# A change to a kernel

A Trainium2 kernel in raw Bass. Each change is traced through the code before it is run; then its result is given, and at the end why.

## The inputs

From the reference program:

~~~python
D_MODEL = 1024
BATCH = 1
SEQ = 1024
DEPTH = 1
DEC_BATCH = 8
DEC_SEQ = 8
PAST_LEN = 2048
PAGE_SIZE = 128
HEAD_DIM = 64
N_ATT_HEADS = 12
ATT_WIDTH = N_ATT_HEADS * HEAD_DIM
CONV_WIDTH = D_MODEL - ATT_WIDTH
MIX_WIDTH = ATT_WIDTH + CONV_WIDTH
CONV_K = 31
DILATED_BRANCHES = ((128, 1), (512, 4), (2048, 16))
MAX_WINDOW = 2048
N_BUCKETS = 32
MAX_EXACT = N_BUCKETS // 2
MAX_DISTANCE = 2048
N_MEM = 256
X_HEADS = 4
X_HEAD_DIM = D_MODEL // X_HEADS
D_FF = -(-(8 * D_MODEL) // (3 * 256)) * 256
EPS = 1e-6
ATT_SCALE = HEAD_DIM ** -0.5
X_SCALE = X_HEAD_DIM ** -0.5
kernel_name = 'hybrid_dilated_conformer_decoder_step'
_drawn_inputs = setup_inputs
def setup_inputs(seed: int = 0) -> dict:
    key = jax.random.key(seed)
    ks = jax.random.split(key, 32)
    f32 = jnp.float32
    buf_len = min(MAX_WINDOW, PAST_LEN)
    def nrm(k, shape, scale=1.0):
        return jax.random.normal(k, shape, f32) * scale
    def gain(k, shape):
        return 1.0 + 0.05 * jax.random.normal(k, shape, f32)
    return {
        'x_prompt': nrm(ks[0], (BATCH, SEQ, D_MODEL)),
        'x_sample': nrm(ks[1], (DEC_BATCH, DEC_SEQ, D_MODEL)),
        'mem_prompt': nrm(ks[2], (BATCH, N_MEM, D_MODEL)),
        'cache_win_k': nrm(ks[3], (DEPTH, DEC_BATCH, buf_len, N_ATT_HEADS, HEAD_DIM)),
        'cache_win_v': nrm(ks[4], (DEPTH, DEC_BATCH, buf_len, N_ATT_HEADS, HEAD_DIM)),
        'cache_conv': nrm(ks[5], (DEPTH, DEC_BATCH, CONV_K - 1, CONV_WIDTH), 0.5),
        'cache_mem_k': nrm(ks[6], (DEPTH, DEC_BATCH, N_MEM, X_HEADS, X_HEAD_DIM)),
        'cache_mem_v': nrm(ks[7], (DEPTH, DEC_BATCH, N_MEM, X_HEADS, X_HEAD_DIM)),
        'rpb_table': nrm(ks[8], (N_BUCKETS, N_ATT_HEADS), 0.5),
        'norm_mix_g': gain(ks[9], (DEPTH, D_MODEL)),
        'w_in': nrm(ks[10], (DEPTH, D_MODEL, 3 * ATT_WIDTH + 2 * CONV_WIDTH), D_MODEL ** -0.5),
        'conv_w': nrm(ks[11], (DEPTH, CONV_K, CONV_WIDTH), CONV_K ** -0.5),
        'conv_b': nrm(ks[12], (DEPTH, CONV_WIDTH), 0.02),
        'conv_ln_g': gain(ks[13], (DEPTH, CONV_WIDTH)),
        'conv_ln_b': nrm(ks[14], (DEPTH, CONV_WIDTH), 0.02),
        'w_out': nrm(ks[15], (DEPTH, MIX_WIDTH, D_MODEL), MIX_WIDTH ** -0.5),
        'norm_x_g': gain(ks[16], (DEPTH, D_MODEL)),
        'norm_mem_g': gain(ks[17], (DEPTH, D_MODEL)),
        'w_xq': nrm(ks[18], (DEPTH, D_MODEL, X_HEADS * X_HEAD_DIM), D_MODEL ** -0.5),
        'w_xk': nrm(ks[19], (DEPTH, D_MODEL, X_HEADS * X_HEAD_DIM), D_MODEL ** -0.5),
        'w_xv': nrm(ks[20], (DEPTH, D_MODEL, X_HEADS * X_HEAD_DIM), D_MODEL ** -0.5),
        'w_xo': nrm(ks[21], (DEPTH, X_HEADS * X_HEAD_DIM, D_MODEL), (X_HEADS * X_HEAD_DIM) ** -0.5),
        'norm_ffn_g': gain(ks[22], (DEPTH, D_MODEL)),
        'w_ffn_gate': nrm(ks[23], (DEPTH, D_MODEL, D_FF), D_MODEL ** -0.5),
        'w_ffn_up': nrm(ks[24], (DEPTH, D_MODEL, D_FF), D_MODEL ** -0.5),
        'w_ffn_down': nrm(ks[25], (DEPTH, D_FF, D_MODEL), D_FF ** -0.5),
        'norm_final_g': gain(ks[26], (D_MODEL,)),
    }
def setup_inputs(seed=0):
    import zlib
    import numpy as np
    out = dict(_drawn_inputs(seed))
    spreads = {}
    factors = {'conv_b': 4.631, 'conv_ln_g': 2.787, 'conv_ln_b': 8.0, 'norm_x_g': 8.0}
    for name, (base, spread) in spreads.items():
        noise = np.random.default_rng([zlib.crc32(name.encode()), seed]).standard_normal(out[name].shape)
        drawn = base * np.exp(spread * noise) if base else spread * noise
        out[name] = __import__('jax').numpy.asarray(drawn.astype(out[name].dtype))
    for name, factor in factors.items():
        out[name] = (out[name] * factor).astype(out[name].dtype)
    return out
~~~

## The kernel

This version passes the check below. Parts that the changes do not touch are left out, as marked.

~~~python
import math
from contextlib import ExitStack
import numpy as np
import concourse.bass as bass
from concourse import mybir
F32 = mybir.dt.float32
F32R = mybir.dt.float32r
ALU = mybir.AluOpType
ACT = mybir.ActivationFunctionType
AX = mybir.AxisListType
P = 128
D = 1024
KC = D // P
TP = 1024
NB, NI = 8, 8
TS = NB * NI
T = TP + TS
QT = TP // P
# ... lines 19 to 21 left out
HD, NH = 64, 12
AW = HD * NH
CW = D - AW
# ... lines 25 to 27 left out
NM = 256
XH, XD = 4, 256
FF = 2816
FC = FF // P
# ... lines 32 to 48 left out
    use = n // 2 + 1
# ... lines 50 to 65 left out
def layer_step(nc, A):
    ctx = ExitStack()
    with ctx:
        def sem(name):
            return ctx.enter_context(nc.semaphore(name))
        def sb(name, shape, dt=F32, where=ctx):
            return where.enter_context(nc.sbuf_tensor(name, shape, dt))
        bank = [ctx.enter_context(nc.psum_tensor(f"bank{i}", [P, 512], F32)) for i in range(8)]
# ... lines 74 to 77 left out
        ident = sb("ident", [P, P])
# ... lines 79 to 147 left out
        g_hi = sb("g_hi", [P, KC, T], F32R, s3)
        g_lo = sb("g_lo", [P, KC, T], F32R, s3)
# ... lines 150 to 153 left out
        def norm_tools(where, tag):
            return dict(sq=[sb(f"sq{i}{tag}", [P, T], where=where) for i in range(2)],
                        acc=sb(f"acc{tag}", [P, T], where=where),
                        tmp=[sb(f"tmp{i}{tag}", [P, T], where=where) for i in range(2)],
# ... lines 158 to 160 left out
        tools_x = norm_tools(s3a, "x")
        mn = sb("mn", [P, 2, D], where=s3a)
        m_hi = sb("m_hi", [P, KC, NM], F32R, s3a)
        m_lo = sb("m_lo", [P, KC, NM], F32R, s3a)
        m_kv = [[sb(f"m_kv{i}{e}", [P, NM], where=s3a) for i in range(2)] for e in range(2)]
# ... lines 166 to 171 stand in the diff
        s3c = ExitStack()
        qx = sb("qx", [P, KC, TP], where=s3c)
        xp = [sb(f"xp{i}", [P, NM], where=s3c) for i in range(2)]
        xp_T = [sb(f"xp_T{i}", [P, 2, 512], where=s3c) for i in range(2)]
        xmx = sb("xmx", [P, 2], where=s3c)
        xm = sb("xm", [P, 2], where=s3c)
        xrs = sb("xrs", [P, 2], where=s3c)
# ... lines 179 to 194 stand in the diff
        s4 = ExitStack()
        tools_f = norm_tools(s4, "f")
        act_hi = sb("act_hi", [P, 2, T], F32R, s4)
# ... lines 198 to 206 stand in the diff
        N_XO = N_XQ + KC
        N_FFN = N_XO + KC
# ... lines 209 to 219 left out
        x_loaded = [sem(f"x_loaded{i}") for i in range(2)]
# ... lines 221 to 226 left out
        tick = sem("tick")
# ... lines 228 to 255 left out
        stored = sem("stored")
# ... lines 257 to 277 left out
        xr_turned = sem("xr_turned")
# ... lines 279 to 286 left out
        n_diag = sem("n_diag")
        n_bc = sem("n_bc")
# ... lines 289 to 295 stand in the diff
        m_hi_done = sem("m_hi_done")
        m_lo_done = sem("m_lo_done")
# ... lines 298 to 304 left out
        xs_ready = sem("xs_ready")
# ... lines 306 to 308 left out
        xt_turned = sem("xt_turned")
        xt_done = sem("xt_done")
# ... lines 311 to 325 stand in the diff
        f_gated = sem("f_gated")
        f_hi = sem("f_hi")
        f_lo = sem("f_lo")
        d_ready = sem("d_ready")
        d_added = sem("d_added")
# ... lines 331 to 337 stand in the diff
            return (UNITS[s][1] + 1) * P
        def proj_products(slot, rhs_hi, rhs_lo, groups, banks, chunks=KC):
# ... lines 340 to 351 left out
        for which, last in ((0, 2), (1, 5)):
# ... lines 353 to 361 left out
        def _(sp_):
            def hold(s, value):
                sp_.wait_ge(s, value)
                sp_.sem_inc(tick, 1)
# ... lines 366 to 374 left out
            sp_.dma_start(x_nat[0][:, :], x_p[0:P, :]).then_inc(x_loaded[0], 16)
            sp_.dma_start(g_mix[:, :], A["norm_mix_g"].partition_broadcast(P)).then_inc(gmix_loaded, 16)
            sp_.dma_start(x_nat[1][:, :], x_p[P:2 * P, :]).then_inc(x_loaded[1], 16)
# ... lines 378 to 441 left out
            for b in range(NB):
                sp_.dma_start(A["out_sk"][b, BUF - NI:BUF, :], ks_nat[b * NI:(b + 1) * NI, :]).then_inc(stored, 16)
                sp_.dma_start(A["out_sv"][b, BUF - NI:BUF, :], vs_nat[b * NI:(b + 1) * NI, :]).then_inc(stored, 16)
# ... lines 445 to 448 left out
            def load_tiles(dst, src, row0, t0, t1, arrived):
                for t in range(t0, min(t1, FAR)):
                    part = src[bass.ds(row0 + 256 * t, 256), :].rearrange("(j r) c -> j r c", r=16)[:, 0:8, :]
                    sp_.dma_start(dst[:, t, :], part).then_inc(arrived, 16)
                near = max(t0, FAR)
                if t1 > near:
                    sp_.dma_start(dst[:, near:t1, :],
                                  src[bass.ds(row0 + NEAR0 + (near - FAR) * P, (t1 - near) * P), :]
                                  .rearrange("(t p) c -> p t c", p=P)).then_inc(arrived, 16)
# ... lines 458 to 478 left out
            for h in range(NH):
                sp_.dma_start(d_strip[h * NI:(h + 1) * NI, :],
                              bass.AP(tensor=A["g_scratch"].tensor, offset=h * GL + ZERO - 7,
                                      ap=[[1, NI], [1, BUF + NI]])).then_inc(strip_s, 16)
            load_batch(1, 1)
            with sp_.Fori(0, NB // 2 - 1) as i:
                for p in range(2):
                    load_batch(2 * i + (2 + p), p)
# ... lines 487 to 499 stand in the diff
                sp_.dma_start(w_raw[slot][:, :].rearrange("p (k c) -> p k c", c=P), src)\
                   .then_inc(w_loaded[slot], 16)
            with sp_.Fori(1, KC // 2) as i:
                for c in range(2):
                    load_w_at(N_OUT + c, i, 2, A["w_out"][:, bass.ds((2 * i + c) * P, P)]
# ... lines 505 to 510 left out
            with sp_.Fori(1, KC) as i:
                load_mem_w(i)
            with sp_.Fori(0, KC // 2) as i:
                for c in range(2):
                    load_w_at(N_XQ + c, i, 2, A["w_xq"][:, bass.ds((2 * i + c) * P, P)]
                              .rearrange("(k p) c -> p k c", p=P))
            sp_.wait_ge(m_kv_done, 2 * KC + 2)
# ... lines 518 to 539 stand in the diff
                              .rearrange("(k p) c -> p k c", p=P))
            def load_gate_up(n, i, row_i):
                for k, name in enumerate(("w_ffn_gate", "w_ffn_up") * 2):
                    if i is None:
                        load_w(n + k, w_cols(A[name], (k // 2) * P))
                    else:
                        load_w_at(n + k, i, 6, A[name][:, bass.ds((2 * i + (2 + k // 2)) * P, P)]
                                  .rearrange("(k p) c -> p k c", p=P))
                        copy_rows(i, k)
            def load_down(n, i):
                for k in range(2):
                    if i is None:
                        src = A["w_ffn_down"][(FC - 2) * P:FC * P, k * 512:(k + 1) * 512]
                        slot, use = weight_turn(n + k)
                        sp_.wait_ge(w_ready[slot], use - 1)
                    else:
                        src = A["w_ffn_down"][bass.ds(i * (2 * P), 2 * P), k * 512:(k + 1) * 512]
                        slot, use = weight_turn(n + k, i, 6)
                        hold(w_ready[slot], use - 1)
                    sp_.dma_start(w_raw[slot][:, :].rearrange("p (k c) -> p k c", c=512),
                                  src.rearrange("(k p) c -> p k c", p=P)).then_inc(w_loaded[slot], 16)
# ... lines 561 to 566 left out
            def copy_rows(i, k):
                if not copying[0]:
                    return
                src, dst = ((ck_rows, ok_rows), (cv_rows, ov_rows))[k // 3]
                row0 = i * BUF + (k % 3) * third
                sp_.dma_start(dst[bass.ds(row0, third), :], src[bass.ds(row0 + NI, third), :])\
                   .then_inc(stored, 16)
# ... lines 574 to 578 left out
            with sp_.Fori(NB, FFT - 1) as i:
                load_gate_up(N_FFN + 4, i, None)
                load_down(N_FFN + 8, i)
            load_down(N_FFN + 6 * FFT - 2, None)
            for t in range(QT + 1):
# ... lines 584 to 597 stand in the diff
            pool.memset(ones[:, :], 1.0).then_inc(pool_step, 1)
            pool.memset(eps[:, :], EPS).then_inc(pool_step, 1)
            pool.memset(vec_nat[:, :], 0.0).then_inc(pool_step, 1)
            pool.wait_ge(pool_step, 1)
            pool.affine_select(out=ident[:, :], in_=ident[:, :], compare_op=ALU.not_equal, fill=1.0, base=0,
                               pattern=[[-1, P]], channel_multiplier=1).then_inc(pool_step, 1)
            pool.memset(q_blk[:, :, :, :], 0.0).then_inc(pool_step, 1)
            def split(slot, use, first=False, behind=0):
                pool.wait_ge(w_loaded[slot], 16 * use)
                if not first:
                    pool.wait_ge(w_used[slot], use - 1)
                    pool.sem_inc(tick, 1)
                pool.tensor_copy(w_hi[slot][:, :], w_raw[slot][:, :]).then_inc(w_hi_done, 1)
                pool.wait_ge(w_hi_done, 2 * use + (slot - 1 - behind))
                pool.tensor_tensor(w_lo[slot][:, :], w_raw[slot][:, :], w_hi[slot][:, :].bitcast(F32),
                                   ALU.subtract).then_inc(w_ready[slot], 1)
# ... lines 614 to 618 left out
            with pool.Fori(N_MEM // 2 + 1, N_XQ // 2 + 1) as use:
                for slot in range(2):
                    pool.wait_ge(mw_hi, 2 * use + (slot - 1 - N_MEM))
                    pool.tensor_tensor(w_lo[slot][:, :], w_raw[slot][:, :], w_hi[slot][:, :].bitcast(F32),
                                       ALU.subtract).then_inc(w_ready[slot], 1)
# ... lines 624 to 627 left out
        def _(pe):
# ... lines 629 to 632 left out
            pe.transpose(bank[7][:, 128:152], gain_nat[:, :], ident[0:24, 0:24]).then_inc(vec_turned, 1)
# ... lines 634 to 639 left out
            for t in range(QT + 1):
                rows = P if t < QT else TS
# ... lines 642 to 701 left out
            def scores(pair, s):
                hh, qb = UNITS[s]
                half = slice(HD * hh, HD * hh + HD)
# ... lines 705 to 837 left out
            def back(b0, i=None, alone=False):
                p = b0 % 2
                pe.wait_ge(sx_done, b_at(b0, i, 1, 1))
                for j, (t0, t1) in enumerate(((0, 5), (5, 10), (10, 11))):
                    if j == 0 and b0 > 0:
                        pe.wait_ge(so_done, b_at(b0, i, 4, 0))
                    if j and not alone:
                        pe.wait_ge(sr_done, b_at(b0, i, 3, 3 + j))
                        if j == 2:
                            pe.sem_inc(tick, 1)
# ... lines 848 to 870 left out
            turn_out(NB - 2)
            back(NB - 1, alone=True)
            turn_out(NB - 1)
# ... lines 874 to 886 stand in the diff
                prods = [proj_products(s, *rhs, groups, banks[s]) for s in range(2)]
                ng = len(groups)
                with pe.Fori(0, turns) as i:
# ... lines 890 to 962 left out
            for v in range(XU + 3):
                if v < XU:
# ... lines 965 to 970 left out
                    last.then_inc(xs_ready, 1)
# ... lines 972 to 980 left out
                if v >= 3 and (v - 3) % 4 == 3:
# ... lines 982 to 985 left out
                    for c in range(2):
                        if hf >= 2:
                            pe.wait_ge(xv_lo, 2 * (hf - 2) + c + 1)
                        for m in range(2):
                            last = pe.matmul(bank[4 + 2 * (hf % 2) + c][:, :],
                                             mv_nat[:, m, h * XD + c * P:h * XD + (c + 1) * P],
# ... lines 992 to 1043 stand in the diff
            norm_factors(tools_f, 1)
            pe.wait_ge(n_lo, 3 * KC)
            ffn_prods = [[proj_products(s, g_hi, g_lo, GROUPS, bank[3 * s:3 * s + 3]) for s in range(2)]]
# ... lines 1047 to 1097 left out
        def _(act):
            act.wait_ge(pool_step, 5)
            for t in range(QT + 1):
                p, rows = t % 2, (P if t < QT else TS)
# ... lines 1102 to 1104 left out
                act.activation(x_sc[p][0:rows, :], x_nat[p][0:rows, :], ACT.Square,
                               accum_out=ssq[0:rows, p:p + 1]).then_inc(x_rms, 1)
                act.wait_ge(x_rms, 2 * t + 1)
                act.activation(rms[0:rows, p:p + 1], ssq[0:rows, p:p + 1], ACT.Sqrt, bias=eps[0:rows, 0:1],
                               scale=1.0 / D).then_inc(x_rms, 1)
                for tt in ([t - 1] if t else []) + ([t] if t == QT else []):
                    n = P if tt < QT else TS
                    for j in range(2):
                        act.wait_ge(x_turned, 2 * tt + j + 1)
                        src = bank[3 + 2 * (tt % 2) + j][:, :].rearrange("p (k n) -> p k n", k=4)[:, :, 0:n]
# ... lines 1115 to 1135 left out
            def attend(pair):
                for s in range(SLOTS):
# ... lines 1138 to 1147 left out
                    if s < 16:
# ... lines 1149 to 1152 left out
                        act.activation(sp[s % 2][:, 0:n], sp[s % 2][:, 0:n], ACT.Exp,
                                       bias=nmax[:, s % 2:s % 2 + 1],
                                       accum_out=rsum[:, s % 2:s % 2 + 1]).then_inc(ex_done, 1)
# ... lines 1156 to 1163 left out
            for g, (t0, n) in enumerate(GROUPS):
                act.wait_ge(ln_sums, 3 + g + 1)
                act.activation(ln_sd[:, t0:t0 + n], bank[3 + g][:, 0:n], ACT.Sqrt, bias=eps[:, 0:1],
                               scale=1.0 / CW).then_inc(ln_act, 1)
            for c in range(2):
                for g, (t0, n) in enumerate(GROUPS):
                    act.wait_ge(ln_step, 10 + 3 * c + g + 1)
                    act.activation(ln_sq[:, c, t0:t0 + n], y_conv[:, c, t0:t0 + n], ACT.Identity,
                                   bias=half_vec[:, c, 1:2], scale=half_vec[:, c, 0:1]).then_inc(ln_act, 1)
# ... lines 1173 to 1182 left out
            def softmax(b0, i=None):
                p = b0 % 2
                act.wait_ge(snm_done, s_at(b0, i, 2, 2))
                act.activation(srow[p][:, :], srow[p][:, :], ACT.Exp, bias=snm[:, p:p + 1],
                               accum_out=srs[:, p:p + 1]).then_inc(sx_done, 1)
# ... lines 1188 to 1224 left out
            for t in range(2):
                if t:
                    act.wait_ge(m_step, 2 * t)
                act.activation(tools_x["tmp"][0][:, 0:D], mn[:, t, :], ACT.Square,
                               accum_out=m_ssq[:, t:t + 1]).then_inc(m_step, 1)
# ... lines 1230 to 1239 left out
            def root(tools, turn):
                act.wait_ge(n_sum, turn + 1)
                for a, z, n in ((0, QT, P), (QT, QT + 1, TS)):
                    act.activation(tools["rms"][0:n, a:z], bank[7][0:n, a:z], ACT.Sqrt, bias=eps[0:n, 0:1],
                                   scale=1.0 / D).then_inc(n_rms, 1)
            def hi_part(tools, turn, k):
                    act.wait_ge(n_tmp, 3 * (KC * turn + k + 1))
                    act.activation(g_hi[:, k, :], tools["tmp"][k % 2][:, :], ACT.Copy).then_inc(n_hi, 1)
            squares(tools_x, 0)
            for t in range(2):
                for j in range(2):
                    act.wait_ge(m_turned, 2 * t + j + 1)
                    act.activation(m_hi[:, 4 * j:4 * j + 4, t * P:(t + 1) * P],
                                   (bank[0], bank[1], bank[2], bank[6])[2 * t + j][:, :]
                                   .rearrange("p (k n) -> p k n", k=4), ACT.Copy).then_inc(m_hi_done, 1)
            def mem_w_hi(n):
# ... lines 1256 to 1258 left out
                act.activation(w_hi[slot][:, :], w_raw[slot][:, :], ACT.Copy).then_inc(mw_hi, 1)
# ... lines 1260 to 1266 left out
            for c in range(KC):
                for kv in range(2):
# ... lines 1269 to 1272 left out
                    act.activation(m_kv[c % 2][kv][:, :], bank[kv][:, 0:NM], ACT.Copy).then_inc(m_read, 1)
# ... lines 1274 to 1279 left out
            for v in range(XH * QT + 4):
                if v < XH * QT:
# ... lines 1282 to 1285 left out
                    act.activation(xp[v % 2][:, :], bank[v % 2][:, 0:NM], ACT.Exp, bias=xmx[:, v % 2:v % 2 + 1],
                                   accum_out=xrs[:, v % 2:v % 2 + 1]).then_inc(xe_done, 1)
                if 2 <= v < XH * QT + 2:
# ... lines 1289 to 1293 left out
                    act.activation(xp_T[hf % 2][:, :, (u % 4) * P:(u % 4 + 1) * P],
                                   bank[2 + u % 2][:, 0:NM].rearrange("p (m n) -> p m n", m=2), ACT.Copy)\
                       .then_inc(xt_done, 1)
                if v >= 4 and (v - 4) % 4 == 3:
                    hf = (v - 4) // 4
                    for c in range(2):
                        act.wait_ge(xv_ready, 2 * hf + c + 1)
# ... lines 1301 to 1328 stand in the diff
                hi_part(tools_f, 1, k)
            def tanhs(n, i=None):
# ... lines 1331 to 1345 left out
            def act_hi_parts(i=None):
                if i is not None:
                    act.wait_ge(d_added, 24 * i + 26)
                for ch in range(2):
                    act.wait_ge(f_gated, 3 * ch + 3 if i is None else 6 * i + (6 + 3 * ch + 3))
                    act.activation(act_hi[:, ch, :], gated[:, ch, :], ACT.Copy).then_inc(f_hi, 1)
# ... lines 1352 to 1356 left out
            for k in range(KC):
# ... lines 1358 to 1360 left out
                act.activation(tools_f["sq"][k % 2][:, :], xT[:, k, :], ACT.Square).then_inc(r_squared, 1)
                act.wait_ge(r_squared, 2 * KC + k + 1)
                act.activation(xT[:, k, :], xT[:, k, :], ACT.Copy, scale=gains[:, 2 * KC + k:2 * KC + k + 1])\
                   .then_inc(y_scaled, 1)
            root(tools_f, 2)
# ... lines 1366 to 1376 stand in the diff
        def _(dve):
            def tab(ins):
# ... lines 1379 to 1415 left out
            def lo_part(t):
                n = P if t < QT else TS
                for j in range(2):
                    dve.wait_ge(hi_done, 2 * t + j + 1)
                    src = bank[3 + 2 * (t % 2) + j][:, :].rearrange("p (k n) -> p k n", k=4)[:, :, 0:n]
                    dve.tensor_tensor(h_lo[:, 4 * j:4 * j + 4, t * P:t * P + n], src,
                                      h_hi[:, 4 * j:4 * j + 4, t * P:t * P + n].bitcast(F32),
                                      ALU.subtract).then_inc(lo_done, 1)
            for t in range(QT + 1):
                p, rows = t % 2, (P if t < QT else TS)
                dve.wait_ge(x_rms, 2 * t + 2)
                dve.reciprocal(rinv[0:rows, p:p + 1], rms[0:rows, p:p + 1]).then_inc(x_rinv, 1)
# ... lines 1428 to 1455 left out
            def read_qkv(pair, m):
# ... lines 1457 to 1463 left out
                src = bank[g][:, 0:w]
# ... lines 1465 to 1473 left out
                else:
                    dve.tensor_scalar(q_T[pair.slot][:, t0:TP], src[:, 0:LAST_P], HD ** -0.5, None, ALU.mult)
                    for hh in range(2):
                        half = slice(HD * hh, HD * hh + HD)
# ... lines 1478 to 1481 left out
            def read_kv(pair, j):
# ... lines 1483 to 1489 left out
                dst, new = (v_nat[pair.slot], vs_nat) if j < 3 else (k_nat, ks_nat)
# ... lines 1491 to 1716 left out
                        dve.tensor_tensor(tools["acc"][:, :], tools["acc"][:, :], tools["sq"][s][:, :], ALU.add)\
# ... lines 1718 to 1735 left out
                    dve.scalar_tensor_tensor(out=x if turn == 2 else tools["tmp"][k % 2][:, t0:t0 + n], in0=x,
                                             scalar=gains[:, KC * turn + k:KC * turn + k + 1],
                                             in1=bank[3 + g][:, 0:n],
                                             op0=ALU.mult, op1=ALU.mult).then_inc(n_tmp, 1)
            def norm_lo(tools, turn, k):
                dve.wait_ge(n_hi, KC * (turn + 1) + k + 1)
                dve.tensor_tensor(g_lo[:, k, :], tools["tmp"][k % 2][:, :], g_hi[:, k, :].bitcast(F32),
                                  ALU.subtract).then_inc(n_lo, 1)
# ... lines 1744 to 1770 left out
            dve.sem_inc(m_kv_done, 2)
# ... lines 1772 to 1779 left out
            dve.sem_inc(xq_done, 6)
            with dve.Fori(0, KC // 2) as i:
                for s in range(2):
                    slot, use = weight_turn(N_XQ + s, i, 2)
                    for g, (t0, n) in enumerate(GROUPS):
# ... lines 1785 to 1791 left out
                        dve.tensor_scalar(qx[:, 2 * i + s, t0:t1], bank[3 * s + g][:, 0:t1 - t0], XD ** -0.5, None,
                                          ALU.mult).then_inc(xq_done, 1)
            for v in range(XH * QT + 5):
                if v < XH * QT:
                    dve.wait_ge(xs_ready, v + 1)
# ... lines 1797 to 1801 left out
                if 1 <= v < XH * QT + 1:
# ... lines 1803 to 1805 left out
                    dve.reciprocal(xrr[:, at], xrs[:, at]).then_inc(xn_done, 1)
                    dve.wait_ge(xn_done, 2 * u + 1)
                    dve.tensor_scalar(xp[u % 2][:, :], xp[u % 2][:, :], xrr[:, at], None, ALU.mult)\
                       .then_inc(xn_done, 1)
                if v >= 5 and (v - 5) % 4 == 3:
                    hf = (v - 5) // 4
                    for c in range(2):
                        dve.wait_ge(xv_hi, 2 * hf + c + 1)
# ... lines 1814 to 1849 stand in the diff
            for k in range(KC):
# ... lines 1851 to 1854 left out
            def gate(n, i=None):
                base = 0 if i is None else 4
                for ch in range(2):
                    for k in range(2):
                        slot, use = weight_turn(n + 2 * ch + k, i, 6)
                        for g, (t0, w) in enumerate(GROUPS):
# ... lines 1861 to 1870 left out
                            else:
# ... lines 1872 to 1877 left out
                                dve.scalar_tensor_tensor(out=out, in0=out, scalar=0.5, in1=bank[3 + g][:, 0:w],
                                                         op0=ALU.mult, op1=ALU.mult).then_inc(f_gated, 1)
# ... lines 1880 to 1887 left out
                dve.tensor_tensor(tools_f["acc"][:, :], tools_f["acc"][:, :], tools_f["sq"][k % 2][:, :], ALU.add)\
# ... lines 1889 to 1905 left out
            dve.sem_inc(d_added, 2)
# ... lines 1907 to 1912 left out
            dve.memset(tools_f["acc"][:, :], 0.0).then_inc(r_summed, 1)
            add_down(N_FFN + 6 * FFT - 2)
            sum_squares(KC - 1)
            inverse_roots(tools_f, 2)
# ... lines 1917 to 1925 stand in the diff
        'cache_mem_v', 'rpb_table', 'norm_mix_g', 'w_in', 'conv_w', 'conv_b', 'conv_ln_g', 'conv_ln_b', 'w_out',
        'norm_x_g', 'norm_mem_g', 'w_xq', 'w_xk', 'w_xv', 'w_xo', 'norm_ffn_g', 'w_ffn_gate', 'w_ffn_up',
        'w_ffn_down', 'norm_final_g']
_OUTS = [('out_yp', (1, TP, D)), ('out_ys', (NB, NI, D)), ('out_pk', (1, 1, TP, NH, HD)),
         ('out_pv', (1, 1, TP, NH, HD)), ('out_conv_p', (1, 1, HIST, CW)), ('out_mk', (1, 1, NM, XH, XD)),
         ('out_mv', (1, 1, NM, XH, XD)), ('out_sk', (1, NB, BUF, NH, HD)), ('out_sv', (1, NB, BUF, NH, HD)),
# ... lines 1932 to 1961 left out
        views[name] = nc.dram_tensor(f"{name}_dram", shape, _mybir.dt.from_np(_np.dtype('float32')),
                                     kind="ExternalOutput").ap()
# ... lines 1964 to 1970 left out
~~~

## The check

Each version is built for the chip and then run in the instruction-level simulator with its race detector on. The run must end, and the outputs must be finite and agree with the reference within bounds. A version can fail by a data race, a semaphore race, a deadlock, NaN or inf, wrong values, a read of memory that it has not written, or a refusal by the build. The simulator fills memory that was never written with NaN and refuses most reads of bytes that still belong to an earlier tile.

## Change 1, to the kernel above

~~~diff
--- before.py
+++ after.py
@@ -166,6 +166,8 @@
         mk_nat = tools_x["sq"][0][:, 0:2 * P].rearrange("p (t c) -> p t c", t=2)
         m_stat = sb("m_stat", [P, 6], where=s3a)
         m_ssq, m_rms, m_rinv = m_stat[:, 0:2], m_stat[:, 2:4], m_stat[:, 4:6]
+        xr_slot = [mn[:, 0, :], mn[:, 1, :]] + [tools_x["sq"][i][:, 0:D] for i in range(2)] \
+            + [tools_x["tmp"][0][:, 0:D], tools_x["acc"][:, 0:D]]
         s3a.close()
         s3b = ExitStack()
         qx_s = sb("qx_s", [P, KC, TS], where=s3b)
@@ -179,16 +181,13 @@
         xrr = sb("xrr", [P, 2], where=s3c)
         s3c.close()
         s3d = ExitStack()
-        ck = [sb(f"ck{i}", [P, 2, D], where=s3d) for i in range(2)]
-        cv = [sb(f"cv{i}", [P, 2, D], where=s3d) for i in range(2)]
-        ckt = sb("ckt", [P, 16, P], where=s3d)
-        cs_T = sb("cs_T", [P, 2, 256], where=s3d)
-        cs = sb("cs", [P, 2, NM], where=s3d)
-        cp_T = sb("cp_T", [P, 2, 256], where=s3d)
-        cmx = sb("cmx", [P, 2], where=s3d)
-        cm = sb("cm", [P, 2], where=s3d)
-        crs = sb("crs", [P, 2], where=s3d)
-        crr = sb("crr", [P, 2], where=s3d)
+        c_kv = [sb(f"c_kv{i}", [P, 2, D], where=s3d) for i in range(4)]
+        ckt = [sb(f"ckt{i}", [P, 512], where=s3d) for i in range(2)]
+        cq_pad = [sb(f"cq_pad{i}", [P, 320], where=s3d) for i in range(2)]
+        cs = [sb(f"cs{i}", [P, NM], where=s3d) for i in range(2)]
+        cp_T = [sb(f"cp_T{i}", [P, 2, P], where=s3d) for i in range(2)]
+        c_out = [sb(f"c_out{i}", [P, D], where=s3d) for i in range(2)]
+        c_stat = sb("c_stat", [P, 2, 4], where=s3d)
         s3d.close()
         s3b.close()
         s3m.close()
@@ -198,9 +197,11 @@
         act_lo = sb("act_lo", [P, 2, T], F32R, s4)
         gated = sb("gated", [P, 2, T], where=s4)
         f_th = sb("f_th", [P, T], where=s4)
-        y_nat = [sb(f"y_nat{i}", [P, D], where=s4) for i in range(2)]
         s4.close()
         s3.close()
+        s5 = ExitStack()
+        y_nat = [sb(f"y_nat{i}", [P, D], where=s5) for i in range(QT + 1)]
+        s5.close()
         N_OUT = FIRST_QKV + 3 * PAIRS
         N_MEM = N_OUT + KC
         N_XQ = N_MEM + 2 * KC
@@ -289,7 +290,6 @@
         n_tmp = sem("n_tmp")
         n_hi = sem("n_hi")
         n_lo = sem("n_lo")
-        c_step = sem("c_step")
         m_in = sem("m_in")
         m_step = sem("m_step")
         m_turned = sem("m_turned")
@@ -311,15 +311,23 @@
         xv_ready = sem("xv_ready")
         xv_hi = sem("xv_hi")
         xv_lo = sem("xv_lo")
-        ck_in = [sem(f"ck_in{i}") for i in range(2)]
-        cv_in = [sem(f"cv_in{i}") for i in range(2)]
-        ck_turned = [sem(f"ck_turned{i}") for i in range(2)]
-        ck_done = [sem(f"ck_done{i}") for i in range(2)]
+        c_in = [sem(f"c_in{i}") for i in range(4)]
+        cq_ready = sem("cq_ready")
+        ct_turned = [sem(f"ct_turned{i}") for i in range(2)]
+        ct_done = [sem(f"ct_done{i}") for i in range(2)]
         cs_ready = sem("cs_ready")
-        cs_done = sem("cs_done")
+        c_act = sem("c_act")
+        c_dve = sem("c_dve")
+        c_turned = sem("c_turned")
         co_ready = sem("co_ready")
+        co_done = [sem(f"co_done{i}") for i in range(2)]
+        co_turned = sem("co_turned")
         co_hi = sem("co_hi")
         co_lo = sem("co_lo")
+        c_zero = sem("c_zero")
+        def own_head(h):
+            return bank[h // 2][:, 256 * (h % 2):256 * (h % 2) + 256]\
+                .rearrange("p (c b r) -> p c b r", c=2, b=4)[:, :, :, NI * h:NI * h + NI]
         f_ready = sem("f_ready")
         f_tanh = sem("f_tanh")
         f_gate = sem("f_gate")
@@ -331,7 +339,6 @@
         y_scaled = sem("y_scaled")
         y_turned = sem("y_turned")
         y_done = [sem(f"y_done{i}") for i in range(2)]
-        y_out = [sem(f"y_out{i}") for i in range(2)]
         UNITS = [(hh, qb) for hh in range(2) for qb in range(QT)]
         SLOTS = len(UNITS) + 1
         def unit_keys(s):
@@ -487,13 +494,13 @@
             sp_.wait_ge(so_done, 4 * NB)
             sp_.dma_start(tools_x["tmp"][1][:, 0:D], A["norm_mem_g"].partition_broadcast(P)).then_inc(m_in, 16)
             for t in range(QT + 1):
-                if t >= 2:
-                    sp_.wait_ge(xr_turned, 2 * (t - 1))
+                if t >= 6:
+                    sp_.wait_ge(xr_turned, 2 * (t - 5))
                 rows, src = (P, x_p[t * P:(t + 1) * P, :]) if t < QT else (TS, x_s)
-                sp_.dma_start(mn[0:rows, t % 2, :], src).then_inc(x_loaded[t % 2], 16)
+                sp_.dma_start(xr_slot[t % 6][0:rows, :], src).then_inc(x_loaded[t // 3 % 2], 16)
             for t in range(2):
-                sp_.wait_ge(xr_turned, 2 * (QT + t))
-                sp_.dma_start(mn[:, 1 - t, :], A["mem_prompt"][(1 - t) * P:(2 - t) * P, :]).then_inc(m_in, 16)
+                sp_.wait_ge(xr_turned, 2 * (t + 7))
+                sp_.dma_start(mn[:, t, :], A["mem_prompt"][t * P:(t + 1) * P, :]).then_inc(m_in, 16)
             def load_w_at(n, i, per, src):
                 slot, use = weight_turn(n, i, per)
                 hold(w_ready[slot], use - 1)
@@ -518,22 +525,16 @@
             sp_.dma_start(A["out_mv"].rearrange("(t p) c -> p t c", p=P), mv_nat[:, :, :]).then_inc(stored, 16)
             for c in range(2):
                 load_w(N_XO + c, w_cols(A["w_xo"], c * P))
-            sp_.wait_ge(xv_lo, 16)
-            def load_mem(dst, name, b, arrived):
-                sp_.dma_start(dst[:, :, :], A[name].rearrange("b t c -> (b t) c")[bass.ds(b * NM, NM), :]
-                              .rearrange("(t p) c -> p t c", p=P)).then_inc(arrived, 16)
-            for b in range(2):
-                load_mem(ck[b], "cache_mem_k", b, ck_in[b])
-            for b in range(2):
-                load_mem(cv[b], "cache_mem_v", b, cv_in[b])
-            with sp_.Fori(0, NB // 2 - 1) as i:
-                for p in range(2):
-                    hold(cs_ready, 2 * i + (p + 1))
-                    load_mem(ck[p], "cache_mem_k", 2 * i + (2 + p), ck_in[p])
-            with sp_.Fori(0, NB // 2 - 1) as i:
-                for p in range(2):
-                    hold(co_ready, 2 * i + (p + 1))
-                    load_mem(cv[p], "cache_mem_v", 2 * i + (2 + p), cv_in[p])
+            for n in range(2 * NB):
+                name, b = (("cache_mem_k", n) if n < NB else ("cache_mem_v", n - NB))
+                if n < 4:
+                    sp_.wait_ge(xs_ready, QT * (n + 1))
+                elif n < NB + 4:
+                    sp_.wait_ge(ct_turned[1], 2 * (n - 3))
+                else:
+                    sp_.wait_ge(co_ready, 2 * (n - NB - 3))
+                sp_.dma_start(c_kv[n % 4][:, :, :], A[name][b, :, :].rearrange("(t p) c -> p t c", p=P))\
+                   .then_inc(c_in[n % 4], 16)
             with sp_.Fori(1, KC // 2) as i:
                 for c in range(2):
                     load_w_at(N_XO + c, i, 2, A["w_xo"][:, bass.ds((2 * i + c) * P, P)]
@@ -584,14 +585,12 @@
                 sp_.wait_ge(y_done[0], t + 1)
                 sp_.wait_ge(y_done[1], t + 1)
                 rows, dst = (P, A["out_yp"][t * P:(t + 1) * P, :]) if t < QT else (TS, A["out_ys"])
-                sp_.dma_start(dst, y_nat[t % 2][0:rows, :]).then_inc(y_out[t % 2], 16)
-            sp_.wait_ge(y_out[0], 16 * 5)
-            sp_.wait_ge(y_out[1], 16 * 4)
+                sp_.dma_start(dst, y_nat[t][0:rows, :]).then_inc(stored, 16)
             sp_.wait_ge(mk_out, 16 * KC)
             sp_.wait_ge(v_out[0], 48)
             sp_.wait_ge(v_out[1], 48)
             sp_.wait_ge(k_out, 96)
-            sp_.wait_ge(stored, 16 * (3 + 2 * NB + 1 + 6 * NB))
+            sp_.wait_ge(stored, 16 * (3 + 2 * NB + 1 + 6 * NB + QT + 1))
         @block.gpsimd
         def _(pool):
             pool.memset(ident[:, :], 0.0).then_inc(pool_step, 1)
@@ -874,13 +873,14 @@
             pe.wait_ge(so_done, 4 * NB)
             for t in range(QT + 1):
                 rows = P if t < QT else TS
-                pe.wait_ge(x_loaded[t % 2], 16 * (5 - t % 2 + t // 2 + 1))
+                if t % 3 == 0:
+                    pe.wait_ge(x_loaded[t // 3 % 2], (16 * 8, 16 * 7, 16 * 11)[t // 3])
                 for j in range(2):
                     if t >= 2:
                         pe.wait_ge(xr_done[j], t - 1)
                     for k in range(4):
                         last = pe.transpose(bank[3 + 2 * (t % 2) + j][:, k * P:k * P + rows],
-                                            mn[0:rows, t % 2, (4 * j + k) * P:(4 * j + k + 1) * P],
+                                            xr_slot[t % 6][0:rows, (4 * j + k) * P:(4 * j + k + 1) * P],
                                             ident[0:rows, 0:rows])
                     last.then_inc(xr_turned, 1)
             def project_stream(n0, turns, step, rhs, banks, groups, free, ready, free_per, base=0):
@@ -992,52 +992,58 @@
                                              xp_T[hf % 2][:, m, :], start=m == 0, stop=m == 1)
                         last.then_inc(xv_ready, 1)
             pe.wait_ge(xv_lo, 16)
-            with pe.Fori(0, NB // 2) as i:
-                for p in range(2):
-                    b = 2 * i + p
-                    pe.wait_ge(ck_in[p], 16 * i + 16)
-                    for j in range(4):
-                        pe.wait_ge(ck_done[j % 2], 4 * i + (2 * p + j // 2 + 1))
-                        for k in range(4):
-                            t, cc = divmod(4 * j + k, KC)
-                            last = pe.transpose(bank[j][:, k * P:(k + 1) * P], ck[p][:, t, cc * P:(cc + 1) * P],
-                                                ident[:, :])
-                        last.then_inc(ck_turned[j % 2], 1)
-                    for e in range(2):
-                        pe.wait_ge(ck_done[e], 4 * i + (2 * p + 4))
-                    pe.wait_ge(cs_done, 2 * i + (p + 1))
-                    for t in range(2):
-                        for h in range(XH):
-                            for c in range(2):
-                                last = pe.matmul(bank[4 + p][:, 32 * t + 8 * h:32 * t + 8 * h + 8],
-                                                 ckt[:, 8 * t + 2 * h + c, :],
-                                                 qx_s[:, 2 * h + c, bass.ts(b, NI)], start=c == 0, stop=c == 1)
-                    last.then_inc(cs_ready, 1)
-            pe.wait_ge(cs_done, NB + 2)
-            for rg in range(2):
-                for t in range(2):
-                    last = pe.transpose(bank[6][:, rg * NM + t * P:rg * NM + (t + 1) * P],
-                                        cs_T[:, t, rg * P:(rg + 1) * P], ident[:, :])
-            last.then_inc(c_step, 1)
-            pe.wait_ge(c_step, 8)
-            for rg in range(2):
-                for t in range(2):
-                    last = pe.transpose(bank[7][:, t * NM + rg * P:t * NM + (rg + 1) * P],
-                                        cs[:, rg, t * P:(t + 1) * P], ident[:, :])
-            last.then_inc(c_step, 1)
-            pe.wait_ge(c_step, 10)
-            with pe.Fori(0, NB // 2) as i:
-                for p in range(2):
-                    b = 2 * i + p
-                    pe.wait_ge(cv_in[p], 16 * i + 16)
-                    pe.wait_ge(co_lo, 2 * i + (p + 1))
-                    for cc in range(KC):
-                        for t in range(2):
-                            last = pe.matmul(bank[p][:, 8 * cc:8 * cc + 8], cv[p][:, t, cc * P:(cc + 1) * P],
-                                             cp_T[:, t, bass.ds(32 * b + 8 * (cc // 2), NI)],
-                                             start=t == 0, stop=t == 1)
-                    last.then_inc(co_ready, 1)
-            pe.wait_ge(co_lo, NB + 2)
+            for q in range(XH * NB + 1):
+                if q < XH * NB:
+                    b, h = divmod(q, XH)
+                    if h == 0:
+                        pe.wait_ge(c_in[b % 4], 16 * (b // 4 + 1))
+                    if q >= 2:
+                        pe.wait_ge(ct_done[q % 2], q // 2)
+                    for c in range(2):
+                        for m in range(2):
+                            last = pe.transpose(bank[q % 2][:, (2 * c + m) * P:(2 * c + m + 1) * P],
+                                                c_kv[b % 4][:, m, (2 * h + c) * P:(2 * h + c + 1) * P], ident[:, :])
+                    last.then_inc(ct_turned[q % 2], 1)
+                if q >= 1:
+                    b, h = divmod(q - 1, XH)
+                    if h == 0:
+                        pe.wait_ge(cq_ready, b + 1)
+                    pe.wait_ge(ct_done[(q - 1) % 2], (q - 1) // 2 + 1)
+                    for c in range(2):
+                        last = pe.matmul(bank[4 + b // 4][32 * (b % 4):32 * (b % 4) + 32, 0:NM],
+                                         cq_pad[b % 2][:, 32 * (2 * h + c):32 * (2 * h + c) + 32],
+                                         ckt[(q - 1) % 2][:, c * NM:(c + 1) * NM], start=h == 0 and c == 0,
+                                         stop=h == XH - 1 and c == 1)
+                    if h == XH - 1:
+                        last.then_inc(cs_ready, 1)
+            for e in range(2):
+                pe.wait_ge(c_act, 2 * e + 1)
+                for m in range(2):
+                    last = pe.transpose(bank[2 + e][:, m * P:(m + 1) * P], cs[e][:, m * P:(m + 1) * P], ident[:, :])
+                last.then_inc(c_turned, 1)
+                pe.wait_ge(c_act, 2 * e + 2)
+                for b4 in range(4):
+                    b = 4 * e + b4
+                    pe.wait_ge(c_in[b % 4], 16 * (b // 4 + 3))
+                    for half in range(2):
+                        if e and b4 == 0:
+                            pe.wait_ge(co_done[half], 1)
+                        for m in range(2):
+                            last = pe.matmul(bank[6 + half][32 * b4:32 * b4 + 32, :],
+                                             cp_T[e][:, m, 32 * b4:32 * b4 + 32],
+                                             c_kv[b % 4][:, m, 512 * half:512 * half + 512],
+                                             start=m == 0, stop=m == 1)
+                        last.then_inc(co_ready, 1)
+            for e in range(2):
+                for half in range(2):
+                    pe.wait_ge(co_done[half], e + 1)
+                    if e:
+                        pe.wait_ge(co_lo, 2 * half + 2)
+                    for k in range(4):
+                        last = pe.transpose(bank[half][:, k * P:(k + 1) * P],
+                                            c_out[e][:, (4 * half + k) * P:(4 * half + k + 1) * P], ident[:, :])
+                    last.then_inc(co_turned, 1)
+            pe.wait_ge(co_lo, 8)
             project_stream(N_XO, KC // 2, None, (g_hi, g_lo), residual_banks, GROUPS,
                            r_added, r_ready, 6, 30)
             norm_sums(tools_f, 1)
@@ -1301,28 +1307,38 @@
                         act.activation(g_hi[:, 2 * (hf // 2) + c, 512 * (hf % 2):512 * (hf % 2) + 512],
                                        bank[4 + 2 * (hf % 2) + c][:, :], ACT.Copy).then_inc(xv_hi, 1)
             act.wait_ge(xv_lo, 16)
-            act.sem_inc(ck_done[0], 2)
-            with act.Fori(0, NB // 2) as i:
-                for p in range(2):
-                    for j in (0, 2):
-                        act.wait_ge(ck_turned[0], 4 * i + (2 * p + j // 2 + 1))
-                        act.activation(ckt[:, 4 * j:4 * j + 4, :], bank[j][:, :].rearrange("p (k n) -> p k n", k=4),
-                                       ACT.Copy).then_inc(ck_done[0], 1)
-            act.wait_ge(c_step, 3)
-            for rg in range(2):
-                act.activation(cs[:, rg, :], bank[6][:, rg * NM:(rg + 1) * NM], ACT.Exp, bias=cmx[:, rg:rg + 1],
-                               accum_out=crs[:, rg:rg + 1]).then_inc(c_step, 1)
-            act.wait_ge(c_step, 9)
-            act.activation(cp_T[:, :, :], bank[7][:, :].rearrange("p (t n) -> p t n", t=2), ACT.Copy)\
-               .then_inc(c_step, 1)
-            with act.Fori(0, NB // 2) as i:
-                for p in range(2):
-                    b = 2 * i + p
-                    act.wait_ge(co_ready, 2 * i + (p + 1))
-                    act.sem_inc(tick, 1)
-                    act.activation(g_hi[:, :, bass.ds(TP + b * NI, NI)],
-                                   bank[p][:, 0:TS].rearrange("p (k i) -> p k i", k=KC), ACT.Copy)\
-                       .then_inc(co_hi, 1)
+            def keys_of(b):
+                for h in (0, 2):
+                    act.wait_ge(ct_turned[0], 2 * b + h // 2 + 1)
+                    act.activation(ckt[0][:, :], bank[0][:, :], ACT.Copy).then_inc(ct_done[0], 1)
+            def exp_of(e):
+                act.wait_ge(c_dve, 2 * e + 2)
+                act.activation(cs[e][:, :], bank[4 + e][:, 0:NM], ACT.Exp, bias=c_stat[:, e, 1:2],
+                               accum_out=c_stat[:, e, 2:3]).then_inc(c_act, 1)
+            def turned_of(e):
+                act.wait_ge(c_turned, e + 1)
+                act.activation(cp_T[e][:, :, :], bank[2 + e][:, 0:NM].rearrange("p (m n) -> p m n", m=2), ACT.Copy)\
+                   .then_inc(c_act, 1)
+            for b in range(4):
+                keys_of(b)
+            keys_of(4)
+            exp_of(0)
+            for b in range(5, NB):
+                keys_of(b)
+            turned_of(0)
+            exp_of(1)
+            for e in range(2):
+                act.wait_ge(c_dve, 5 + e)
+                act.wait_ge(co_ready, 8 * e + 7)
+                act.activation(c_out[e][:, 0:512], bank[6][:, :], ACT.Copy, scale=c_stat[:, e, 3:4])\
+                   .then_inc(co_done[0], 1)
+                if e == 0:
+                    turned_of(1)
+            for e in range(2):
+                for h in range(XH):
+                    act.wait_ge(co_turned, 2 * e + h // 2 + 1)
+                    act.activation(g_hi[:, 2 * h:2 * h + 2, TP + 32 * e:TP + 32 * e + 32]
+                                   .rearrange("p c (b i) -> p c b i", b=4), own_head(h), ACT.Copy).then_inc(co_hi, 1)
             squares(tools_f, 1)
             root(tools_f, 1)
             for k in range(KC):
@@ -1366,11 +1382,9 @@
             for t in range(QT + 1):
                 n = P if t < QT else TS
                 act.wait_ge(y_turned, 2 * t + 1)
-                if t >= 2:
-                    act.wait_ge(y_out[t % 2], 16 * (t // 2))
                 if t == 0:
                     act.wait_ge(n_rinv, 6)
-                act.activation(y_nat[t % 2][0:n, 0:512], (bank[0], bank[2])[t % 2][0:n, :], ACT.Copy,
+                act.activation(y_nat[t][0:n, 0:512], (bank[0], bank[2])[t % 2][0:n, :], ACT.Copy,
                                scale=tools_f["rinv"][0:n, t:t + 1])\
                    .then_inc(y_done[0], 1)
         @block.vector
@@ -1814,36 +1828,46 @@
                         at = (slice(None), 2 * (hf // 2) + c, slice(512 * (hf % 2), 512 * (hf % 2) + 512))
                         dve.tensor_tensor(g_lo[at], bank[4 + 2 * (hf % 2) + c][:, :], g_hi[at].bitcast(F32),
                                           ALU.subtract).then_inc(xv_lo, 1)
-            dve.sem_inc(ck_done[1], 2)
-            dve.sem_inc(cs_done, 2)
-            with dve.Fori(0, NB // 2) as i:
-                for p in range(2):
-                    b = 2 * i + p
-                    for j in (1, 3):
-                        dve.wait_ge(ck_turned[1], 4 * i + (2 * p + j // 2 + 1))
-                        dve.tensor_copy(ckt[:, 4 * j:4 * j + 4, :], bank[j][:, :].rearrange("p (k n) -> p k n", k=4))\
-                           .then_inc(ck_done[1], 1)
-                    dve.wait_ge(cs_ready, 2 * i + (p + 1))
-                    dve.tensor_copy(cs_T[:, :, bass.ts(b, 32)], bank[4 + p][:, 0:64].rearrange("p (t r) -> p t r", t=2))\
-                       .then_inc(cs_done, 1)
-            dve.wait_ge(c_step, 1)
-            dve.tensor_reduce(cm[:, :], bank[6][:, :].rearrange("p (r m) -> p r m", r=2), AX.X, ALU.max)\
-               .then_inc(c_step, 1)
-            dve.wait_ge(c_step, 2)
-            dve.tensor_scalar(cmx[:, :], cm[:, :], -1.0, None, ALU.mult).then_inc(c_step, 1)
-            dve.wait_ge(c_step, 5)
-            dve.reciprocal(crr[:, :], crs[:, :]).then_inc(c_step, 1)
-            dve.wait_ge(c_step, 6)
-            for rg in range(2):
-                dve.tensor_scalar(cs[:, rg, :], cs[:, rg, :], crr[:, rg:rg + 1], None, ALU.mult).then_inc(c_step, 1)
-            dve.sem_inc(co_lo, 2)
-            with dve.Fori(0, NB // 2) as i:
-                for p in range(2):
-                    b = 2 * i + p
-                    dve.wait_ge(co_hi, 2 * i + (p + 1))
-                    at = (slice(None), slice(None), bass.ds(TP + b * NI, NI))
-                    dve.tensor_tensor(g_lo[at], bank[p][:, 0:TS].rearrange("p (k i) -> p k i", k=KC),
-                                      g_hi[at].bitcast(F32), ALU.subtract).then_inc(co_lo, 1)
+            def pad_queries(b):
+                if b >= 2:
+                    dve.wait_ge(cs_ready, b - 1)
+                for c in range(2):
+                    last = dve.tensor_copy(cq_pad[b % 2][:, 32 * c:32 * c + 288].rearrange("p (h r) -> p h r", h=XH)
+                                           [:, :, 0:NI],
+                                           qx_s[:, :, b * NI:(b + 1) * NI].rearrange("p (h c) i -> p h c i", c=2)
+                                           [:, :, c, :])
+                last.then_inc(cq_ready, 1)
+            for p in range(2):
+                last = dve.memset(cq_pad[p][:, :], 0.0)
+            last.then_inc(c_zero, 1)
+            dve.wait_ge(c_zero, 1)
+            pad_queries(0)
+            for b in range(NB):
+                if b < NB - 1:
+                    pad_queries(b + 1)
+                for h in (1, 3):
+                    dve.wait_ge(ct_turned[1], 2 * b + h // 2 + 1)
+                    dve.tensor_copy(ckt[1][:, :], bank[1][:, :]).then_inc(ct_done[1], 1)
+                if b % 4 == 3:
+                    e = b // 4
+                    dve.wait_ge(cs_ready, b + 1)
+                    dve.tensor_reduce(c_stat[:, e, 0:1], bank[4 + e][:, 0:NM], AX.X, ALU.max).then_inc(c_dve, 1)
+                    dve.wait_ge(c_dve, 2 * e + 1)
+                    dve.tensor_scalar(c_stat[:, e, 1:2], c_stat[:, e, 0:1], -1.0, None, ALU.mult).then_inc(c_dve, 1)
+            for e in range(2):
+                dve.wait_ge(c_act, 2 * e + 1)
+                dve.reciprocal(c_stat[:, e, 3:4], c_stat[:, e, 2:3]).then_inc(c_dve, 1)
+                dve.wait_ge(c_dve, 5 + e)
+                dve.wait_ge(co_ready, 8 * e + 8)
+                dve.tensor_scalar(c_out[e][:, 512:D], bank[7][:, :], c_stat[:, e, 3:4], None, ALU.mult)\
+                   .then_inc(co_done[1], 1)
+            for e in range(2):
+                for h in range(XH):
+                    dve.wait_ge(co_hi, 4 * e + 2 * (h // 2) + 2)
+                    at = (slice(None), slice(2 * h, 2 * h + 2), slice(TP + 32 * e, TP + 32 * e + 32))
+                    dve.tensor_tensor(g_lo[at].rearrange("p c (b i) -> p c b i", b=4), own_head(h),
+                                      g_hi[at].rearrange("p c (b i) -> p c b i", b=4).bitcast(F32), ALU.subtract)\
+                       .then_inc(co_lo, 1)
             add_residual(N_XO, tools_f, 1)
             inverse_roots(tools_f, 1)
             diagonals(tools_f, 1)
@@ -1917,9 +1941,7 @@
             for t in range(QT + 1):
                 n = P if t < QT else TS
                 dve.wait_ge(y_turned, 2 * t + 2)
-                if t >= 2:
-                    dve.wait_ge(y_out[t % 2], 16 * (t // 2))
-                dve.tensor_scalar(y_nat[t % 2][0:n, 512:D], (bank[1], bank[6])[t % 2][0:n, :],
+                dve.tensor_scalar(y_nat[t][0:n, 512:D], (bank[1], bank[6])[t % 2][0:n, :],
                                   tools_f["rinv"][0:n, t:t + 1], None, ALU.mult)\
                    .then_inc(y_done[1], 1)
 _INS = ['x_prompt', 'x_sample', 'mem_prompt', 'cache_win_k', 'cache_win_v', 'cache_conv', 'cache_mem_k',
~~~

### Trace

1. Hunks in order.
   - `xr_slot`: six row slots over `mn`, `tools_x` `sq`, `tmp[0]`, `acc`.
   - s3d: `c_kv` x4, `ckt` x2, `cq_pad`, `cs`, `cp_T`, `c_out`, `c_stat` replace the old set.
   - `y_nat`: nine tiles in a new s5 after `s3.close()`.
   - Semaphores: `c_step`, `ck_*`, `cv_in`, `cs_done`, `y_out` go; `c_in`, `ct_*`, `c_act`, `c_dve`, `co_done` and others come; `own_head` is added.
   - SP: x reload, mem_prompt, cache loads, y stores.
   - PE: x turns, then cross attention of the samples on banks 0 to 7.
   - ACT and DVE: the matching halves; the y waits are removed.

2. Reload of x. Do the counts on `x_loaded` hold? The first phase loaded tiles 0, 2, 4, 6, 8 on semaphore 0 (five) and four on semaphore 1, as the old formula `5 - t % 2` says. Now tiles 0-2 bring semaphore 0 to 8, tiles 3-5 bring semaphore 1 to 7, and tiles 6-8 bring semaphore 0 to 11: `(16 * 8, 16 * 7, 16 * 11)`. Can tile 6's increments satisfy the wait for 128 early? Tile 6 waits `xr_turned` 2, which PE gives only after that wait. Tile 8 waits 6, so tile 2 has left slot 2. PE has turned six tiles before it needs 176, so no cycle arises.

3. Slot owners. `tmp[1]` holds norm_mem_g and is not a slot. mem_prompt 0 goes to `mn[:, 0]` after `xr_turned` 14, when tile 6 is turned; half 1 after 16, when tile 7 is. Later writers of `sq`, `acc` and `tmp[0]` work for the residual and memory norms, except those of `mk_nat`, a view of `sq[0]`. The ACT square into `tmp[0]` reads `mn` loaded after those waits. What lay under `sq` and `acc` before `so_done` 32 is in left-out lines; the loads are behind the same wait as the old loads of `mn` and `tmp[1]`.

4. Early `c_kv` loads. May SP write them before the prompt attention ends? s3d begins where s3c began, and `qx` is 8*1024*4 = 32768 bytes, so `c_kv[n]`, 8192 bytes each, covers exactly chunks 2n and 2n+1, the query chunks of head n. SP waits `xs_ready`, `QT * (n + 1)`: 8, 16, 24, 32. Units go head by head (`hf // 2` is the head in the value step), so the scores of head n are finished. `ckt`, `cq_pad` and later buffers lie over `xp` and `xp_T`; ACT writes after `xv_lo` 16, and DVE after its `xv_hi` waits, which follow PE's value matmuls. That overlap closes.

5. Later loads. n=4 waits `ct_turned[1]` 2, batch 0's head 3 turned, and PE runs in program order. n=8 (V0 over K4) waits 10; n=11 waits 16. n=12 (V4 over V0) waits `co_ready` 2, both halves of batch 0; n=15 waits 8. PE's thresholds are 16*(b//4+1) for K and 16*(b//4+3) for V: 16, 32, 48, 64 per slot. Each reload follows consumption of the previous one, so only one transfer per semaphore counts at a time.

6. Padded queries. Element (h, c, i) is written at 32c+72h+i. The window for (h, c) starts at 64h+32c, so it lands in column 8h+i of 32; the last index is 32+216+7 = 255, inside 320. Everything else in a window is zero from the memset. Is the memset ordered? `c_zero` is raised by the second memset; the Trainium skill's PSUM page calls the VectorE queue strict FIFO, and DVE waits on it before copying. `pad_queries(b)` waits `cs_ready` b-1, batch b-2 finished.

7. Key pipeline. q=0: turns to bank 0; ACT copies to `ckt[0]`. q=2 waits `ct_done[0]` 1. The matmul for q-1 waits (q-1)//2+1: q-1=31 wants 16, and DVE gives 2 per batch, 16. `ckt[q%2]` is overwritten only after the turn of q+2, issued behind the matmul of q. Is there a cycle with `pad_queries(b+1)`? It wants `cs_ready` b, from the matmul of q-1=4b-1 at trip 4b, whose copy DVE made in trip b-1. That is satisfied.

8. Score accumulation. Outputs are bank 4+b//4, partitions 32*(b%4), 256 columns, start on h=0 c=0, stop on h=3 c=1. The Trainium skill says `first_mm` clears bits per bank and 32-partition quadrant, so each batch owns a region. Column positions 0/32/64/96 are listed as legal there. Rows of other heads receive zero products, so 8h+i ends as the correct sum.

9. Softmax. DVE reduces bank 4 after `cs_ready` 4 while PE goes on to bank 5. `c_dve` runs 1, 2 (e=0), 3, 4 (e=1), 5, 6 (reciprocals). `exp_of` waits 2 and 4; the scaling waits 5+e on both engines. `c_act` runs exp0=1, turned0=2, exp1=3, turned1=4; PE waits 1, 2, 3, 4. Does ACT stall `exp_of(0)` behind PE? `cs_ready` 4 comes at q=16, which needs only keys 0-3, already copied. No stall.

10. Values. Each matmul contracts 128 memories into 32 rows by 512 columns, banks 6 and 7. ACT reads bank 6 at `co_ready` 7 (batch 3, half 0) while PE writes bank 7; DVE reads bank 7 at 8. For e=1, PE waits `co_done[half]` 1 before rewriting. Its `c_act` 4 needs ACT's `turned_of(1)`, placed after the e=0 copy, which needs only `co_ready` 7. No cycle.

11. Return to `g_hi`/`g_lo`. Chunk 4*half+k sits at k*128; `own_head(3)` takes bank 1, columns 256-511, rows 24-31 of each batch, so chunks 6 and 7. The AP has three free dims (2, 4, 8). DVE waits `co_hi` 2 for bank 0 and 4 for bank 1, so ACT has left the bank. For e=1 PE waits `co_lo` 2 and 4. Last values: `co_turned` 4, `co_hi` 8, `co_lo` 8, as PE waits.

12. Output tiles. Nine `y_nat` tiles are 36864 bytes at the base of s3, over `g_hi` (34816) and part of `g_lo`; `tools_f` `rinv` lies above both. Their last readers are FFN matmuls, before PE's `y_turned` turns in program order. Each tile is written once, so the removed `y_out` waits guarded nothing left. The bank waits remain. `stored` gains 9 and the final wait adds `QT + 1`.

13. Weighing. No printed line gives a fault; the residue is the unseen tenants under the new x slots. The riskiest access is the DMA into `c_kv` while prompt scores still run over `qx`, closed by `sp_.wait_ge(xs_ready, QT * (n + 1))` together with the exact 8192-byte match. The forecast is a pass.

Verdict before the run: it passes the check (chance of passing: 80 in 100).

### Result

The version passed the check.

## Why change 1 passed

A near version failed with a data race:

~~~text
PsumBankConflict: PSUM bank conflict (core 0): DVE READ(bank0) and the earlier Activation READ(bank0) both use PSUM bank 0, partitions 0-31, and nothing orders them: the earlier instruction is Activation instruction #606 and engine DVE is only synchronized with Activation instructions through #605.
Prior Instruction I-8738 : ACT Activation wait:S[co_turned]>=1 out=[dt.float32r@g_hi_set+3200:[[8704, 128], [1088, 2], [1, 32]]] in=[dt.float32@bank0_set+264:[[512, 128], [32, 8], [1, 8]], 0, 1, 0] func=ActivationFunctionType.Copy  update:S[co_hi]++1
[cut]
~~~

From that version to this one:

~~~diff
--- before.py
+++ after.py
@@ -1864,5 +1864,5 @@
             for e in range(2):
                 for h in range(XH):
-                    dve.wait_ge(co_hi, 4 * e + h + 1)
+                    dve.wait_ge(co_hi, 4 * e + 2 * (h // 2) + 2)
                     at = (slice(None), slice(2 * h, 2 * h + 2), slice(TP + 32 * e, TP + 32 * e + 32))
                     dve.tensor_tensor(g_lo[at].rearrange("p c (b i) -> p c b i", b=4), own_head(h),
~~~

The easiest place to break is the last stage of the sample attention. `own_head` takes `bank[h // 2]`, so heads 0 and 1 share bank 0, and heads 2 and 3 share bank 1. ACT copies each head to `g_hi`, and DVE subtracts from the same bank into `g_lo`. Disjoint columns are not enough: the PSUM page of the Trainium skill measures a ScalarE read beside a VectorE read of one bank and quadrant as a collision.

The passing line is `dve.wait_ge(co_hi, 4 * e + 2 * (h // 2) + 2)`. For e=0 it waits 2, 2, 4, 4, and for e=1 it waits 6, 6, 8, 8, so DVE starts on a bank only when ACT has finished both heads in it. The near version waited `4 * e + h + 1`, which is 1 for head 0. Its message names ACT #606, reading `bank0_set+264`. That offset is 256 + 8, so it is head 1, and DVE was ordered only through #605, head 0.

The other side is closed too. Before PE refills a bank for e=1 it waits `co_lo`, `2 * half + 2`, which is 2 or 4. By then both DVE reads of that bank are done, and so are the ACT reads before them.

The simulator's pass shows nothing about a chip run (not run).

The trace in hindsight. Step 11 decided it: "DVE waits `co_hi` 2 for bank 0 and 4 for bank 1". Step 13 ranked the `c_kv` loads as the riskiest access instead.

Step 4, "`ckt`, `cq_pad` and later buffers lie over `xp` and `xp_T`": by declared sizes `c_out` starts 10752 bytes after `c_kv`, past `xp_T`'s end at 10240.

Step 9, "needs only keys 0-3": trip 16 first waits `c_in[0]` 32, and its matmul follows `cq_ready` 4.

Step 10, "needs only `co_ready` 7": that copy also waits `c_dve` 5, which needs `c_act` 1. None of these makes a cycle.

Steps 3 and 12 rested partly on left-out lines: the tenants under the x slots, the place of `g_hi` in s3, and the final turns. The pass settles these doubts for the simulator.

To carry over. To keep: when ACT and DVE both read results packed several to one PSUM bank and quadrant, check that every ACT read there is ordered with every DVE read, for example that the second engine waits for the first engine's last read and not just for the piece it needs, and that PE's refill waits for both.
